# A change to a kernel

A Trainium2 kernel in Tile. Each change is traced through the code before it is run; then its result is given, and at the end why.

## The inputs

From the reference program:

~~~python
D_MODEL = 1024
BATCH = 1
SEQ = 256
DEPTH = 1
HEAD_DIM = 64
MIX_WIDTH = D_MODEL
WIDTH_A = MIX_WIDTH // 2
WIDTH_B = MIX_WIDTH - WIDTH_A
N_HEADS_A = WIDTH_A // HEAD_DIM
DIFF_V_DIM = 2 * HEAD_DIM
N_HEADS_B = WIDTH_B // DIFF_V_DIM
DILATED_PATTERNS = ((128, 1), (512, 4), (2048, 16))
D_FF = 2816
CONV_WIDTH = 3
NUM_BUCKETS = 32
MAX_DISTANCE = 2048
N_BIAS_HEADS = N_HEADS_A + N_HEADS_B
Q_BLOCK = 128
EPS = 1e-6
NEG = -1e30
PROJ_WIDTH = 3 * WIDTH_A + 2 * N_HEADS_B * 2 * HEAD_DIM + WIDTH_B
CTX_LEN = 256
GRID_W = 64
MIX_WIDTH_2 = D_MODEL
HY_WIDTH = MIX_WIDTH_2 // 2
HG_WIDTH = MIX_WIDTH_2 - HY_WIDTH
HG_HEADS = 4
HG_HEAD_DIM = HG_WIDTH // HG_HEADS
HY_ORDER = 2
HY_SHORT = 3
HY_BANDS = 16
HY_POS_DIM = 2 * HY_BANDS + 1
HY_FILTER_HIDDEN = 64
HY_DECAY_TARGET = 1e-2
HY_FAST_DECAY = 0.3
HY_SLOW_DECAY = 1.5
HY_WINDOW_SHIFT = 0.05
CHUNK = 64
N_EXPERTS = 16
CAPACITY_FACTOR = 2
EXPERT_FF = 2 * D_MODEL
IN_COLS = 3 * HY_WIDTH + 5 * HG_WIDTH
def setup_inputs(seed=0):
    out = dict(first_inputs(seed))
    for name, value in second_inputs(seed + 1).items():
        if name != "x":
            out[name + "_2"] = value
    return out
def setup_inputs(seed=0):
    import zlib
    import numpy as np
    out = dict(_drawn_inputs(seed))
    spreads = {}
    factors = {'norm1_g': 3.06,
     'q_norm_a': 7.298,
     'k_norm_a': 8.0,
     'q_norm_b': 6.647,
     'k_norm_b': 6.339,
     'lambda_k1': 7.873,
     'lambda_q2': 8.0,
     'lambda_k2': 8.0,
     'conv_b': 4.768,
     'ctx_2': 8.0,
     'c_ctx_2': 8.0,
     'ada_b_2': 3.243,
     'norm1_g_2': 3.586,
     'hy_conv_b_2': 8.0,
     'hy_freq1_2': 8.0,
     'hy_freq2_2': 8.0,
     'hy_norm_g_2': 6.25,
     'hg_lb_2': 8.0,
     'hg_norm_g_2': 8.0,
     'norm2_g_2': 6.467}
    for name, (base, spread) in spreads.items():
        noise = np.random.default_rng([zlib.crc32(name.encode()), seed]).standard_normal(out[name].shape)
        drawn = base * np.exp(spread * noise) if base else spread * noise
        out[name] = __import__('jax').numpy.asarray(drawn.astype(out[name].dtype))
    for name, factor in factors.items():
        out[name] = (out[name] * factor).astype(out[name].dtype)
    return out
~~~

## The kernel

This version passes the check below. Parts that the changes do not touch are left out, as marked.

~~~python
import math
from contextlib import ExitStack
import numpy as np
import concourse.bass as bass
import concourse.tile as tile
from concourse import mybir
F32 = mybir.dt.float32
F32R = mybir.dt.float32r
U8 = mybir.dt.uint8
I32 = mybir.dt.int32
AF = mybir.ActivationFunctionType
OP = mybir.AluOpType
PSUM = bass.MemoryType.PSUM
DRAM = bass.MemoryType.DRAM
D = 1024
S = 256
KT = D // 128
F1 = 2816
NE = 16
CAP = 32
FE = 2048
EPS = 1e-6
_VECS = [
# ... lines 24 to 28 left out
_HALF = ["q_norm_a", "k_norm_a", "q_norm_b", "k_norm_b"]
_PAD = ["lambda_q1", "lambda_k1", "lambda_q2", "lambda_k2",
        "hy_pos_b1_2", "hy_freq1_2", "hy_pos_b2_2", "hy_freq2_2"]
_VOFF = {}
# ... lines 33 to 36 left out
NV = _o
_BIG = ["x", "ctx_2", "w_ada", "w_in", "w_out", "w_up", "w_down", "ada_w_2", "w_in_2", "w_out_2",
        "router_w_2", "exp_w1_2", "exp_w3_2", "exp_w2_2", "rel_bias", "hy_pos_w1_2", "hy_pos_w2_2",
        "hy_pos_w3_2", "b_ada", "ada_b_2", "final_g_2"]
def _pack_vectors(inputs):
    cols = []
    for n, w in _VECS:
        cols.append(np.ascontiguousarray(inputs[n]).reshape(w, 128))
    for n in _HALF:
        v = np.ascontiguousarray(inputs[n]).reshape(64)
        cols.append(np.concatenate([v, v]).reshape(1, 128))
    for n in _PAD:
        v = np.ascontiguousarray(inputs[n]).reshape(64)
        cols.append(np.concatenate([v, np.zeros(64, np.float32)]).reshape(1, 128))
    return np.ascontiguousarray(np.concatenate(cols, axis=0).T)
def _constants():
    f32 = np.float32
# ... lines 54 to 66 left out
    iota = np.tile(np.arange(1, CAP + 1, dtype=f32)[None], (128, 1))
# ... lines 68 to 74 left out
    L = S
# ... lines 76 to 106 left out
def host_arrays(inputs):
    arrays = {"k_vecs": _pack_vectors(inputs)}
    for n in _BIG:
        a = np.ascontiguousarray(inputs[n])
        arrays[n] = a
    arrays.update(_constants())
    return {"in_" + k: v for k, v in arrays.items()}
def drive(main, *sides):
    done = [0] * len(sides)
    for i, f in enumerate(main):
        f()
        for j, (g, m) in enumerate(sides):
            while done[j] * len(main) < m * (i + 1):
                next(g, None)
                done[j] += 1
class Prog:
    NRAW, NW, NMB = 7, 14, 7
    def __init__(self, tc, A, out, es, dbg=None):
        self.tc, self.nc, self.A, self.out = tc, tc.nc, A, out
        self.dbg = dbg or (lambda name, ap: None)
        self.keep = es.enter_context(tc.tile_pool(name="keep", bufs=1))
        self.ring = es.enter_context(tc.tile_pool(name="ring", bufs=1))
        self.ps = es.enter_context(tc.tile_pool(name="ps", bufs=1, space=PSUM))
        self.dr = es.enter_context(tc.tile_pool(name="dr", bufs=1, space=DRAM))
        self.nl = 0
        self.sin = None
        self.pool_share = 3
    def raw(self, name="raw"):
        return self.ring.tile([128, 1024], F32, name=name, tag="raw", bufs=self.NRAW)
    def w(self, name):
        return self.cross.tile([128, 512], F32R, name=name, tag="w", bufs=self.NW)
    def hx(self, name, dt=F32):
        return self.cross.tile([128, 1024], dt, name=name, tag="hx", bufs=8)
    def cx(self, name, dt=F32):
        return self.cross.tile([128, 1024], dt, name=name, tag="cx", bufs=3)
    def s4(self, name, dt=F32):
        return self.sb.tile([128, 1024], dt, name=name, tag="s4", bufs=self.NS4)
    def s2(self, name, dt=F32, tag="s2"):
        return self.sb.tile([128, 512], dt, name=name, tag=tag, bufs=self.NS2[tag])
    def n2(self, name, dt=F32):
        return self.nb.tile([128, 512], dt, name=name, tag="n2", bufs=self.NN2)
    def s1(self, name, tag="s1"):
        return self.sb.tile([128, 256], F32, name=name, tag=tag, bufs=self.NS1[tag])
    def tiny(self, name, n):
        return self.nb.tile([128, n], F32, name=name, tag=name, bufs=2)
    def yx(self, name, dt=F32):
        return self.keep.tile([128, 1024], dt, name=name, tag="yx", bufs=4)
    def bank(self, tag, name, bufs=1):
        return self.ps.tile([128, 512], F32, name=name, tag=tag, bufs=bufs)
    def mm(self, name="mm"):
        return self.bank("mm", name, 2)
    def pj(self, name="pj"):
        return self.bank("pj", name, 2)
    def acc(self, name):
        return [self.bank(f"b{i}", name) for i in range(4)]
    def sub(self, l, x, r, eng=None):
        if eng is None:
            self.nl += 1
            eng = self.nc.gpsimd if self.nl % self.pool_share == 0 else self.nc.vector
        eng.tensor_tensor(out=l, in0=x, in1=r.bitcast(F32), op=OP.subtract)
    def split(self, x, r, l, eng=None):
        self.nc.scalar.activation(r, x, AF.Copy)
        self.sub(l, x, r, eng)
    def split_w(self, x):
        k = x.shape[1]
        r, l = (self.w(n).rearrange("p (k c) -> p k c", k=k) for n in ("wr", "wl"))
        self.split(x, r, l)
        return r, l
    def load_k8(self, w, c0):
        out = []
        for i in range(2):
            r3 = self.raw().rearrange("p (k c) -> p k c", k=4)
            self.nc.sync.dma_start(out=r3, in_=w.rearrange("(k p) c -> p k c", p=128)[:, 4 * i:4 * i + 4, c0:c0 + 256])
            out.append(r3)
        return out
    def proj_T(self, w, c0, hn, ps):
        mm = self.nc.tensor.matmul
        raws = self.load_k8(w, c0)
        for m in range(2):
            for i in range(2):
                wr, wl = self.split_w(raws[i][:, :, m * 128:m * 128 + 128])
                for j in range(4):
                    k = 4 * i + j
                    xr, xl = hn[k]
                    mm(ps[:, m, :], wr[:, j, :], xr, start=k == 0, stop=False)
                    mm(ps[:, m, :], wr[:, j, :], xl, start=False, stop=False)
                    mm(ps[:, m, :], wl[:, j, :], xr, start=False, stop=k == KT - 1)
    def proj_R(self, w, c0, hn, ps):
        mm = self.nc.tensor.matmul
        raws = self.load_k8(w, c0)
        ws = [self.split_w(raws[i // 2][:, 2 * (i % 2):2 * (i % 2) + 2, :]) for i in range(4)]
        for t in range(2):
            sl = slice(t * 128, t * 128 + 128)
            for k in range(KT):
                (wr, wl), j = ws[k // 2], k % 2
                xr, xl = hn[k]
                mm(ps[:, t, :], xr[:, sl], wr[:, j, :], start=k == 0, stop=False)
                mm(ps[:, t, :], xr[:, sl], wl[:, j, :], start=False, stop=False)
                mm(ps[:, t, :], xl[:, sl], wr[:, j, :], start=False, stop=k == KT - 1)
# ... lines 206 to 212 left out
        def mms(c, kk, part):
            wr, wl = part
            sl = slice(c % 4 * 128, c % 4 * 128 + 128)
            xr, xl = xs[kk]
            o = acc[c // 2][:, c % 2 * 256:c % 2 * 256 + 256]
            nc.tensor.matmul(o, wr[:, 0, sl], xr, start=first and kk == 0 and c % 2 == 0, stop=False)
            nc.tensor.matmul(o, wr[:, 0, sl], xl, start=False, stop=False)
            nc.tensor.matmul(o, wl[:, 0, sl], xr, start=False, stop=last and kk == 1 and c % 2 == 1)
# ... lines 221 to 232 left out
    def rsqrt_cols(self, x):
        v = self.nc.vector
        n = x.shape[1]
        y, a = self.tiny("ry", n), self.tiny("ra", n)
        v.tensor_scalar(y.bitcast(I32), x.bitcast(I32), 1, None, op0=OP.arith_shift_right)
        v.tensor_scalar(y.bitcast(I32), y.bitcast(I32), -1.0, float(0x5F3759DF), op0=OP.mult, op1=OP.add)
        for _ in range(3):
            v.scalar_tensor_tensor(a, y, -0.5, x, op0=OP.mult, op1=OP.mult)
            v.tensor_mul(a, a, y)
            v.scalar_tensor_tensor(y, a, 1.5, y, op0=OP.add, op1=OP.mult)
        return y
    def rsqrt(self, ms, y, a):
        nc = self.nc
        if self.sin is not None:
            with self.tc.issue_after(self.sin.ins):
                nc.scalar.preload_act_table_set("natural_log_exp_and_others")
                nc.scalar.activation(y, ms, AF.Ln, bias=self.eps)
            self.sin = None
        else:
            nc.scalar.activation(y, ms, AF.Ln, bias=self.eps)
        nc.scalar.activation(y, y, AF.Exp, scale=-0.5)
        nc.vector.scalar_tensor_tensor(a, ms, EPS, y, op0=OP.add, op1=OP.mult)
        nc.vector.scalar_tensor_tensor(a, a, -0.5, y, op0=OP.mult, op1=OP.mult)
        nc.vector.scalar_tensor_tensor(y, a, 1.5, y, op0=OP.add, op1=OP.mult)
        return y
    def squares(self, b, ms):
        nc = self.nc
        sq = self.n2("sq")
        nc.scalar.activation(sq, self.h[:, 2 * b:2 * b + 2, :].rearrange("p a b -> p (a b)"), AF.Square)
        if b < 3:
            nc.gpsimd.tensor_tensor(out=sq[:, :256], in0=sq[:, :256], in1=sq[:, 256:], op=OP.add)
        for j in range(1 if b < 3 else 2):
            nc.tensor.matmul(ms[:, :256], self.oD, sq[:, j * 256:j * 256 + 256], start=b == 0, stop=b == 3 and j == 1)
    def residual(self, acc, gate, logits=None):
        nc = self.nc
        ms = self.mm("ms")
        for b in range(4):
            for j in range(2):
                c = 2 * b + j
                nc.vector.scalar_tensor_tensor(self.h[:, c, :], acc[b][:, j * 256:j * 256 + 256], gate[:, c:c + 1],
                                               self.h[:, c, :], op0=OP.mult, op1=OP.add)
            self.squares(b, ms)
            if logits:
                for c in (2 * b, 2 * b + 1):
                    nc.tensor.matmul(logits[1][:NE, :S], logits[0][:, c, :], self.h[:, c, :], start=c == 0, stop=c == KT - 1)
        return ms
    def normed(self, ms, then=None):
        rs = self.n2("rs")
        self.rsqrt(ms[:, :256], rs[:, :256], rs[:, 256:])
        if then:
            then(rs[:, :256])
        for b in range(4):
            x = self.n2("xs").rearrange("p (a b) -> p a b", a=2)
            self.nc.vector.tensor_tensor(out=x, in0=self.h[:, 2 * b:2 * b + 2, :],
                                         in1=rs[:, None, :256].to_broadcast([128, 2, 256]), op=OP.mult)
            yield x
    def modulate(self, xs, a, b):
        nc = self.nc
        hn = []
        for p, x in enumerate(xs):
            if p % 2 == 0:
                r, l = self.hx("hr", F32R), self.hx("hl", F32R)
            o = p % 2 * 512
            for j in range(2):
                k = 2 * p + j
                sl = slice(o + j * 256, o + j * 256 + 256)
                nc.scalar.activation(r[:, sl], x[:, j, :], AF.Identity, bias=b[:, k:k + 1], scale=a[:, k:k + 1])
                nc.vector.tensor_scalar(x[:, j, :], x[:, j, :], a[:, k:k + 1], b[:, k:k + 1], op0=OP.mult, op1=OP.add)
                hn.append((r[:, sl], l[:, sl]))
            self.sub(l[:, o:o + 512], x.rearrange("p a b -> p (a b)"), r[:, o:o + 512],
                     nc.vector if p == 0 else nc.gpsimd)
        return hn
    def norm_part(self, of, gain, dst, i, extra=None, ps=None):
        nc = self.nc
        o, y, a = self.n2("no"), self.n2("rsy"), self.n2("rsa")
        nc.scalar.activation(o, of, AF.Square)
        ms = ps or self.bank("b2", "nms")
        nc.tensor.matmul(ms, self.o128, o, start=True, stop=True)
        y = self.rsqrt(ms, y, a)
        nc.vector.scalar_tensor_tensor(o, of, gain, y, op0=OP.mult, op1=OP.mult)
        if extra is not None:
            nc.vector.tensor_tensor(out=o, in0=o, in1=extra, op=OP.mult)
        r, l = (x[:, 512 * i:512 * i + 512] for x in dst)
        self.split(o, r, l, nc.vector)
        return [(r[:, j * 256:j * 256 + 256], l[:, j * 256:j * 256 + 256]) for j in range(2)]
    def ada(self, w, stat, bias, c0, n, cols):
        nc = self.nc
        ps = self.bank("b1", "ada")
        for k in range(KT):
            for i in range(n // 2):
                raw = self.raw()
                nc.sync.dma_start(out=raw, in_=w[k * 128:k * 128 + 128, c0 + i * 1024:c0 + i * 1024 + 1024])
                for g in range(2):
                    q = 32 * (2 * i + g)
                    nc.tensor.matmul(ps[q:q + 32, :], stat[:, k, :], raw[:, g * 512:g * 512 + 512],
                                     start=k == 0, stop=k == KT - 1)
            if k < KT - 1:
                yield
        self.ada_cols(ps, "b1", bias, c0, n, cols)
        yield
    def ada_cols(self, ps, tag, bias, c0, n, cols):
        nc = self.nc
        rows = self.n2("arow")[:32 * n]
        nc.vector.tensor_copy(rows, ps[:32 * n])
        tp = self.bank(tag, "adat", 2 if tag == "mm" else 1).rearrange("p (j r) -> p j r", j=4)
        for j in range(4):
            nc.tensor.transpose(tp[:, j, :32 * n], rows[:, j * 128:j * 128 + 128], self.ident[:32 * n, :32 * n])
        o = c0 // 128
        v4 = lambda x: x.rearrange("p (g j) -> p g j", g=n)
        for i, c in enumerate(cols):
            src = tp[:, :, :32 * n].rearrange("p j (g r) -> p g j r", g=n)[:, :, :, 16 * i]
            nc.vector.tensor_tensor(out=v4(c[:, o:o + 4 * n]), in0=src, in1=v4(self.v(bias, o, 4 * n)), op=OP.add)
    def ada_v(self, w, act, bias, c0, cols):
        nc = self.nc
        a = self.sb.tile([128, 1024], F32, name="adav", tag="adav", bufs=2)
        for k in range(KT):
            raw = self.raw()
            nc.sync.dma_start(out=raw, in_=w[k * 128:k * 128 + 128, c0:c0 + 1024])
            if k:
                nc.vector.scalar_tensor_tensor(a, raw, act[:, k:k + 1], a, op0=OP.mult, op1=OP.add)
            else:
                nc.vector.tensor_scalar(a, raw, act[:, 0:1], None, op0=OP.mult)
            if k < KT - 1:
                yield
        ps = self.mm("ada")
        for g in range(2):
            nc.tensor.matmul(ps[32 * g:32 * g + 32, :], self.one[:, :32], a[:, g * 512:g * 512 + 512],
                             start=True, stop=True)
        yield
        self.ada_cols(ps, "mm", bias, c0, 2, [cols])
        yield
    def silu_rep(self, cols, name):
        nc = self.nc
        n = len(cols)
        st = self.mid.tile([128, KT, 32], F32, name=name)
        acts = []
        for i, c in enumerate(cols):
            a = self.mid.tile([128, KT], F32, name=f"{name}c{i}")
            acts.append(a)
            nc.scalar.activation(a, c, AF.Silu)
            w = 32 // n
            nc.vector.tensor_copy(st[:, :, i * w:(i + 1) * w], a[:, :, None].to_broadcast([128, KT, w]))
        return st, acts[0]
    def scale_cols(self, g, sc, name):
        o = self.keep.tile([128, 8], F32, name=name)
        self.nc.vector.scalar_tensor_tensor(o, sc, 1.0, g, op0=OP.add, op1=OP.mult)
        return o
    def adas(self):
        A = self.A
        w1, w2 = A["in_w_ada"][0], A["in_ada_w_2"][0]
        yield from self.ada(w2, self.st2, "ada_b_2", 0, 4, [self.mod2, self.mod2c])
        yield from self.ada(w1, self.st1, "b_ada", 2048, 4, [self.mod1])
        yield from self.ada(w1, self.st1, "b_ada", 4096, 2, [self.mod1])
        yield from self.ada_v(w1, self.act1, "b_ada", 5120, self.mod1)
        for i in range(2, 6):
            yield from self.ada_v(w2, self.act2, "ada_b_2", i * 1024, self.mod2)
    def v(self, name, i=0, n=None):
        o = _VOFF[name] + i
        return self.vec[:, o:o + (n or 1)]
    def consts(self):
        nc, A, keep, cross = self.nc, self.A, self.keep, self.cross
        self.vec = keep.tile([128, NV], F32, name="vec")
        nc.sync.dma_start(out=self.vec, in_=A["in_k_vecs"])
        self.h = keep.tile([128, KT, S], F32, name="h")
        self.ident = keep.tile([128, 128], F32, name="ident")
        self.eps = keep.tile([128, 1], F32, name="eps")
        nc.vector.memset(self.eps, EPS)
        self.oD = keep.tile([128, 128], F32, name="oD")
        nc.vector.memset(self.oD, 1.0 / D)
        self.o128 = self.mid.tile([128, 128], F32, name="o128")
        nc.vector.memset(self.o128, 1.0 / 128)
        self.one = self.mid.tile([128, 128], F32, name="one")
        nc.vector.memset(self.one, 1.0)
        self.st1, self.act1 = self.silu_rep([self.v("c", 0, 8)], "st1")
        self.st2, self.act2 = self.silu_rep([self.v("c_2", 0, 8), self.v("c_ctx_2", 0, 8)], "st2")
        self.mod1 = keep.tile([128, 48], F32, name="mod1")
        self.mod2 = keep.tile([128, 48], F32, name="mod2")
        self.mod2c = keep.tile([128, 16], F32, name="mod2c")
        self.zT = self.s1("zT")
        nc.sync.dma_start(out=self.zT, in_=A["in_k_c2"][:, :256])
        self.w12 = self.s1("w12")
        nc.gpsimd.memset(self.w12, 0.0)
        nc.sync.dma_start(out=self.w12[0:33, 0:64], in_=A["in_hy_pos_w1_2"][0])
        nc.sync.dma_start(out=self.w12[0:64, 128:192], in_=A["in_hy_pos_w2_2"][0])
        self.w3 = [self.s4("w3") for _ in range(2)]
        for i in range(2):
            nc.gpsimd.memset(self.w3[i][64:128], 0.0)
        nc.sync.dma_start(out=self.ident, in_=A["in_k_c1"][:, :128])
        self.xrow = [self.hx("xrow") for _ in range(2)]
        for t in range(2):
            nc.sync.dma_start(out=self.xrow[t], in_=A["in_x"][0, t * 128:t * 128 + 128, :])
        for i in range(2):
            nc.sync.dma_start(out=self.w3[i][0:64], in_=A["in_hy_pos_w3_2"][0, :, i * 1024:i * 1024 + 1024])
        self.bd = self.sb.tile([128, 128], F32, name="bd")
        nc.sync.dma_start(out=self.bd, in_=A["in_k_c1"][:, 128:256])
    def consts_2(self):
        nc, A = self.nc, self.A
        self.win = self.s4("win")
        nc.sync.dma_start(out=self.win, in_=A["in_k_c2"][:, 256:1280])
    def consts_3(self):
        nc, A, cross = self.nc, self.A, self.cross
        self.lnc = self.sb.tile([128, 512], F32, name="lnc")
        nc.sync.dma_start(out=self.lnc, in_=A["in_k_c1"][:, 256:768])
    def dft(self):
        c2 = self.s4("c2")
        self.nc.sync.dma_start(out=c2, in_=self.A["in_k_c2"][:, 1280:])
        self.fc = c2[:, :512].rearrange("p (t c) -> p t c", t=2)
        self.fs = c2[:, 512:].rearrange("p (t c) -> p t c", t=2)
    def late_consts(self):
        nc, A, cross = self.nc, self.A, self.cross
        self.masks = self.mid.tile([128, 7, 128], U8, name="masks")
        mf = self.s4("mf")[:, :896]
        nc.sync.dma_start(out=mf, in_=A["in_k_masks"])
        nc.vector.tensor_copy(self.masks.rearrange("p a b -> p (a b)"), mf)
        self.zero = self.mid.tile([128, 256], F32, name="zero")
        nc.vector.memset(self.zero, 0.0)
        a0, a1 = self.v("hg_lb_2", 0, 8), self.v("hg_lb_2", 8, 8)
# ... lines 450 to 459 left out
        self.lb = self.mid.tile([128, 8], F32, name="lb")
        nc.vector.tensor_mul(self.lb, e0, e1)
        self.olb = self.mid.tile([128, 8], F32, name="olb")
        nc.vector.tensor_scalar(self.olb, self.lb, -1.0, 1.0, op0=OP.mult, op1=OP.add)
    def rel_bias_rows(self):
        nc, A = self.nc, self.A
        oh = self.s2("oh", tag="bias")[:32]
        nc.sync.dma_start(out=oh, in_=A["in_k_bucket"])
        rb = self.mid.tile([32, 12], F32, name="rb")
        nc.sync.dma_start(out=rb, in_=A["in_rel_bias"])
        ps = self.mm("rbps")
        nc.tensor.matmul(ps[:12, :], rb, oh, start=True, stop=True)
        sbt = self.s2("rbs", tag="bias")
        nc.vector.tensor_copy(sbt[:12], ps[:12])
        self.bias_d = self.dr.tile([12, 512], F32, name="bias_d")
        nc.sync.dma_start(out=self.bias_d, in_=sbt[:12])
    def x_in(self):
        nc = self.nc
        ms = self.bank("b0", "ms0")
        for b in range(4):
# ... lines 480 to 484 left out
            if b % 2:
                nc.scalar.activation(self.h[:, 2 * b:2 * b + 2, :], ps, AF.Copy)
            else:
                nc.vector.tensor_copy(self.h[:, 2 * b:2 * b + 2, :], ps)
# ... lines 489 to 493 left out
        nc.vector.tensor_scalar(a, ps, b, fr, op0=OP.add, op1=OP.mult)
# ... lines 495 to 506 left out
    def filters(self):
# ... lines 508 to 545 left out
        self.finv = self.mid.tile([128, 2, 4], F32, name="finv")
# ... lines 547 to 554 left out
        for o in range(2):
# ... lines 556 to 559 left out
            for f in range(2):
                fsl = slice(f * 128, f * 128 + 128)
                for m, src, dst in ((self.fc, sm, self.fA), (self.fs, df, self.fB)):
                    ps = self.bank("b0" if src is sm else "b3", "fsp")
                    for t in range(2):
                        nc.tensor.matmul(ps, m[:, t, fsl], src[:, t, :], start=t == 0, stop=t == 1)
                    nc.scalar.activation(dst[f][:, o, :], ps, AF.Copy)
            ps = self.bank("b0", "fny")
            for t in range(2):
# ... lines 569 to 571 left out
    def bias_tile(self, h):
        d = self.bias_d
        t = self.s2("bias", tag="bias")
        self.nc.sync.dma_start(out=t.rearrange("p (a b) -> p a b", a=2),
                               in_=bass.AP(tensor=d.tensor, offset=d.offset + 512 * h + 128,
                                           ap=[[1, 128], [-128, 2], [1, 256]]))
        return t
    def qk_norm(self, ps, gain, out, is_q):
        nc = self.nc
        pf = ps.rearrange("p a b -> p (a b)")
        x, y, a = (self.n2(n) for n in ("sq", "rsy", "rsa"))
        nc.scalar.activation(x, pf, AF.Square)
        ms = self.bank("b2", "qms")
        nc.tensor.matmul(ms, self.bd, x, start=True, stop=True)
        y = self.rsqrt(ms, y, a)
        if is_q:
            nc.vector.tensor_mul(x, pf, y)
            for e in range(2):
                pp = slice(64 * e, 64 * e + 64)
                o = out[pp, e::2, :].rearrange("p h (t q) -> p h t q", t=2)[:, :, :, ::-1]
                nc.scalar.activation(o, x[pp].rearrange("p (h t q) -> p h t q", h=2, t=2), AF.Copy)
        else:
            nc.vector.scalar_tensor_tensor(out.rearrange("p a b -> p (a b)"), pf, gain, y, op0=OP.mult, op1=OP.mult)
    def softmax_unit(self, qz, kT, bias, gain=None, prev=None):
        nc = self.nc
        ps = self.mm("sc")
# ... lines 598 to 601 left out
        for t in range(2):
            sl = slice(t * 256, t * 256 + 256)
            nc.vector.tensor_tensor_reduce(s[:, sl], ps[:, sl], bias[:, sl], -0.125, 3e38, OP.add, OP.min,
                                           mn[:, t:t + 1])
        for t in range(2):
            sl = slice(t * 256, t * 256 + 256)
            nc.scalar.activation(s[:, sl], s[:, sl], AF.Exp, bias=mn[:, t:t + 1], scale=-1.0,
                                 accum_out=sm[:, t:t + 1])
        nc.vector.reciprocal(ri, sm)
# ... lines 611 to 619 left out
    def probs_T(self, p):
        nc = self.nc
        pT = self.mm("pT").rearrange("p (a b) -> p a b", a=2)
        for t in range(2):
            for kt in range(2):
                cs = t * 256 + kt * 128
                nc.tensor.transpose(pT[:, kt, t * 128:t * 128 + 128], p[:, cs:cs + 128], self.ident)
        o = self.s2("pTs", tag="pT").rearrange("p (a b) -> p a b", a=2)
        v4 = lambda x: x.rearrange("p a (t q) -> p a t q", t=2)
        nc.scalar.activation(v4(o)[:, :, :, ::-1], v4(pT), AF.Copy)
        return o
    def attn_start(self):
        nc = self.nc
        self.qz, self.kT, self.V = {}, {}, {}
        self.gq = self.mid.tile([128, 2], F32, name="gq")
        for i, x in enumerate("ab"):
            nc.vector.tensor_mul(self.gq[:, i:i + 1], self.v("q_norm_" + x), self.v("k_norm_" + x))
        self.oT = []
    def attn_proj(self, s):
# ... lines 639 to 653 left out
        def vv(i):
            if i == 0:
                self.V[s] = self.s4("va").rearrange("p (t c) -> p t c", t=2)
            ps = self.pj("v").rearrange("p (t c) -> p t c", t=2)
            self.proj_R(w, base + 1024 + i * 256, self.hn, ps)
            self.late = nc.scalar.activation(self.V[s][:, :, i * 256:i * 256 + 256], ps, AF.Copy)
        return [lambda: qk(0, 1), lambda: qk(0, 0), lambda: vv(0),
                lambda: qk(1, 1), lambda: qk(1, 0), lambda: vv(1)]
    def attn_A(self):
# ... lines 663 to 665 left out
        for h in range(9):
            nxt = None
            if h < 8:
                bias = self.bias_tile(h)
                nc.gpsimd.tensor_tensor(out=bias, in0=bias, in1=self.lnc, op=OP.add)
                nxt = self.softmax_unit(self.qz[0, h // 4][:, h % 4, :], self.kT[0][:, h // 2, :], bias)
            if prev is not None:
                g = h - 1
# ... lines 674 to 687 left out
    def attn_B(self):
# ... lines 689 to 697 left out
        nlam = self.mid.tile([128, 1], F32, name="nlam")
# ... lines 699 to 701 left out
        sg = self.mid.tile([128, 1], F32, name="sg")
# ... lines 703 to 705 left out
        for u in range(9):
            nxt = None
            if u < 8:
                h, e = divmod(u, 2)
                if e == 0:
                    bias = self.bias_tile(8 + h)
                nxt = self.softmax_unit(self.qz[1, h // 2][:, 2 * (h % 2) + e, :], self.kT[1][:, h, :], bias,
                                        nlam if e else None, prev if e else None)
            if u and u % 2 == 0:
# ... lines 715 to 725 left out
    def out_proj(self, w, xs, gate, order=(0, 1, 2, 3), logits=None):
        acc = self.acc("wo")
        for n, i in enumerate(order):
            self.down(w, 2 * i, xs[2 * i:2 * i + 2], acc, n == 0, n == 3)
        return self.residual(acc, gate, logits)
    def ffn(self):
        nc = self.nc
        wu, wd = self.A["in_w_up"][0], self.A["in_w_down"][0]
        acc = self.acc("dn")
        us, xs = {}, {}
        def up(i, half):
            ps = self.pj("up").rearrange("p (a b) -> p a b", a=2)
            self.proj_T(wu, half * F1 + i * 256, self.hn, ps)
            u = self.s2("u").rearrange("p (a b) -> p a b", a=2)
            for m in range(2):
                ch = half * 22 + 2 * i + m
                nc.scalar.activation(u[:, m, :], ps[:, m, :], AF.Identity, bias=self.v("conv_b", ch),
                                     scale=self.v("conv_w", 44 + ch))
                nc.vector.scalar_tensor_tensor(u[:, m, 1:], ps[:, m, :S - 1], self.v("conv_w", ch), u[:, m, 1:],
                                               op0=OP.mult, op1=OP.add)
                nc.vector.scalar_tensor_tensor(u[:, m, :S - 1], ps[:, m, 1:], self.v("conv_w", 88 + ch),
                                               u[:, m, :S - 1], op0=OP.mult, op1=OP.add)
            us[half] = u.rearrange("p a b -> p (a b)")
            if half:
                self.last_silu = nc.scalar.activation(us[1], us[1], AF.Silu)
                nc.gpsimd.tensor_tensor(out=us[0], in0=us[0], in1=us[1], op=OP.mult)
                r, l = self.s2("ar", F32R), self.s2("al", F32R)
                self.split(us[0], r, l, nc.vector)
                xs[i] = [(r[:, j * 256:j * 256 + 256], l[:, j * 256:j * 256 + 256]) for j in range(2)]
        def dn(i):
            self.down(wd, 2 * i, xs.pop(i), acc, i == 0, i == 10)
        steps = []
        for i in range(12):
            if i < 11:
                steps += [lambda i=i: up(i, 0), lambda i=i: up(i, 1)]
            if i:
                steps.append(lambda i=i: dn(i - 1))
        return steps, acc
    def gates_from(self, ps, d, i, f, k):
        nc = self.nc
        sg = self.n2("sgm").rearrange("p (a b) -> p a b", a=2)
        nc.scalar.activation(sg, ps, AF.Sigmoid)
        for j in range(2):
            h = 4 * d + 2 * i + j
            nc.vector.tensor_scalar(f[:, 2 * i + j, :], sg[:, j, :], self.olb[:, h:h + 1], self.lb[:, h:h + 1],
                                    op0=OP.mult, op1=OP.add)
        nc.vector.tensor_scalar(k[:, 2 * i:2 * i + 2, :], f[:, 2 * i:2 * i + 2, :], -1.0, 1.0,
                                op0=OP.mult, op1=OP.add)
    v4 = staticmethod(lambda x: x.rearrange("p (h t) -> p h t", h=4))
    def hg_z(self, x, d, i, f, k):
        ps = self.pj("z").rearrange("p (a b) -> p a b", a=2)
        self.proj_T(self.A["in_w_in_2"][0], 2560 + 512 * d + 256 * i, x, ps)
        self.gates_from(ps, d, i, f, k)
    def hg_v(self, x, i, v):
        ps = self.pj("i").rearrange("p (t c) -> p t c", t=2)
        self.proj_R(self.A["in_w_in_2"][0], 2048 + 256 * i, x, ps)
        self.nc.scalar.activation(v[:, :, i * 256:i * 256 + 256], ps, AF.Copy, scale=128.0 ** -0.5)
    def context(self):
        nc, A, v4 = self.nc, self.A, self.v4
# ... lines 785 to 789 left out
        for t in range(2):
            ss = self.tiny("ss", 2)
            for h in range(2):
                junk = self.n2("nj")
                nc.scalar.activation(junk, cx[t][:, h * 512:h * 512 + 512], AF.Square, accum_out=ss[:, h:h + 1])
            m = self.tiny("ms1", 1)
# ... lines 796 to 800 left out
        for p in range(4):
# ... lines 802 to 804 left out
            o = p % 2 * 512
            x = self.n2("xs").rearrange("p (a b) -> p a b", a=2)
            for j in range(2):
                k = 2 * p + j
                sl = slice(o + j * 256, o + j * 256 + 256)
                for t in range(2):
                    nc.tensor.transpose(ps[:, j, t * 128:t * 128 + 128], cx[t][:, k * 128:k * 128 + 128], self.ident)
                nc.scalar.activation(r[:, sl], ps[:, j, :], AF.Identity, bias=b1x[:, k:k + 1], scale=g1x[:, k:k + 1])
                nc.vector.tensor_scalar(x[:, j, :], ps[:, j, :], g1x[:, k:k + 1], b1x[:, k:k + 1],
                                        op0=OP.mult, op1=OP.add)
# ... lines 815 to 817 left out
        V = self.cx("vc").rearrange("p (t c) -> p t c", t=2)
# ... lines 819 to 822 left out
        for d in range(2):
# ... lines 824 to 836 left out
            for t in range(2):
                ps = self.mm("kr")
                for h in range(4):
                    nc.tensor.transpose(ps[:, h * 128:h * 128 + 128], kc[:, h, t * 128:t * 128 + 128], self.ident)
                o = self.n2("krs")
                nc.scalar.activation(o, ps, AF.Copy)
                kr.append(o)
            st = self.mm("st")
# ... lines 845 to 848 left out
            so = self.mid.tile([128, 512], F32, name=f"S{d}")
# ... lines 850 to 852 left out
    def mix_proj(self):
# ... lines 854 to 856 left out
        def hyena_in(j, i):
# ... lines 858 to 862 left out
            for m in range(2):
# ... lines 864 to 866 left out
                p4 = ps[:, m, :].rearrange("p (r c) -> p r c", r=4)
                nc.scalar.activation(o, ps[:, m, :], AF.Identity, bias=self.v("hy_conv_b_2", ch),
                                     scale=self.v("hy_conv_w_2", 12 + ch))
                nc.vector.scalar_tensor_tensor(o4[:, :, 1:], p4[:, :, :63], self.v("hy_conv_w_2", ch),
# ... lines 871 to 873 left out
        def z(d, i):
            if i == 0:
                self.F[d], self.K[d] = v4(self.s4("fl")), v4(self.s4("kl"))
            self.hg_z(self.hn, d, i, self.F[d], self.K[d])
        def silu_T(c0, i, o):
            ps = self.pj("q").rearrange("p (a b) -> p a b", a=2)
            self.proj_T(w, c0 + 256 * i, self.hn, ps)
            s = self.n2("qs").rearrange("p (a b) -> p a b", a=2)
            self.last_sigmoid = nc.scalar.activation(s, ps, AF.Sigmoid)
            nc.vector.tensor_mul(o[:, 2 * i:2 * i + 2, :], ps, s)
        def q(i):
            if i == 0:
                self.q = v4(self.s4("q"))
            silu_T(1536, i, self.q)
        def vv(i):
            if i == 0:
                self.vl = self.s4("vl").rearrange("p (t c) -> p t c", t=2)
            self.hg_v(self.hn, i, self.vl)
        def g(i):
            if i == 0:
                self.sg = v4(self.s4("sg"))
            silu_T(3584, i, self.sg)
# ... lines 896 to 898 left out
    def long_conv(self, vT, order, x, eng):
        nc = self.nc
        vR = []
        for t in range(2):
            ps = self.bank(f"b{t}", "vR")
            for ct in range(4):
                nc.tensor.transpose(ps[:, ct * 128:ct * 128 + 128], vT[:, ct, t * 128:t * 128 + 128], self.ident)
            o = self.n2("vRs")
            nc.scalar.activation(o, ps, AF.Copy)
            vR.append(o)
        yield
        Y = []
        for f in range(2):
            fsl = slice(f * 128, f * 128 + 128)
            U = []
# ... lines 914 to 923 left out
            if f == 0:
                ny = self.n2("ny")[0:1, :]
                nc.vector.tensor_copy(ny, m2[0:1, :])
                nc.vector.memset(m2[0:1, :], 0.0)
# ... lines 928 to 934 left out
        for ct in range(4):
# ... lines 936 to 942 left out
            t1 = self.s1("lc")
            nc.scalar.activation(t1, ps[:, :256], AF.Copy, scale=self.finv[:, order, ct:ct + 1])
            nc.vector.scalar_tensor_tensor(t1, vT[:, ct, :], self.v("hy_bias_2", 4 * order + ct), t1,
                                           op0=OP.mult, op1=OP.add)
# ... lines 947 to 971 left out
    def scan(self):
# ... lines 973 to 975 left out
        AT = self.AT = [v4(self.s4("AT")) for _ in range(2)]
# ... lines 977 to 980 left out
        def scores(xk, xq):
            for t in range(2):
                ps = self.mm("A")
                for h in range(4):
                    sl = slice(t * 128, t * 128 + 128)
                    nc.tensor.matmul(ps[:, h * 128:h * 128 + 128], xk[:, h, sl], xq[:, h, sl], start=True, stop=True)
                yield t, ps.rearrange("p (h c) -> p h c", h=4)
        for t, ps in scores(ks, q):
            nc.scalar.activation(AT[t][:, :, t * 128:t * 128 + 128], ps, AF.Copy)
        yield
        blk = lambda x, b: x.rearrange("p h (n b) -> p (h n) b", b=2 * b)
        tf, tb = ff.rearrange("p h t -> p (h t)"), fb.rearrange("p h t -> p (h t)")
        for lev in range(8):
# ... lines 994 to 997 left out
            for dst, src, sl in ((xq, qf, hi), (xq, qb, lo), (xk, kf, lo), (xk, kb, hi)):
                nc.scalar.activation(blk(dst, b)[:, :, sl], blk(src, b)[:, :, sl], AF.Copy)
            if lev < 7:
                for t, ps in scores(xk, xq):
                    nc.vector.copy_predicated(AT[t][:, :, t * 128:t * 128 + 128],
                                              self.masks[:, lev, None, :].to_broadcast([128, 4, 128]), ps)
            else:
                for t in range(2):
# ... lines 1006 to 1009 left out
                    nc.scalar.activation(AT[t][:, :, (1 - t) * 128:(1 - t) * 128 + 128],
                                         ps.rearrange("p (h c) -> p h c", h=4), AF.Copy)
            tf2, tb2 = (x.rearrange("p (n c) -> p n c", c=2) for x in (tf, tb))
            bc = lambda x, i: x[:, :, i:i + 1].to_broadcast([128, n, b])
# ... lines 1014 to 1045 left out
    def router(self):
# ... lines 1047 to 1050 left out
        self.b2 = self.mod2[:, 24:32]
        rwb = self.n2("rwb")[:, :KT * NE]
        nc.vector.tensor_tensor(out=rwb.rearrange("p (k e) -> p k e", k=KT), in0=self.rw,
                                in1=self.b2[:, :, None].to_broadcast([128, KT, NE]), op=OP.mult)
        sm = self.tiny("rwbs", NE)
        nc.vector.tensor_reduce(sm, rwb.rearrange("p (k e) -> p e k", k=KT), mybir.AxisListType.X, OP.add)
        ps = self.pj("lb")
        nc.tensor.matmul(ps[:NE, :1], sm, self.one[:, :1], start=True, stop=True)
        self.lgb = self.keep.tile([NE, 1], F32, name="lgb")
# ... lines 1060 to 1062 left out
    def route(self, ms, lg):
        nc, A, mo = self.nc, self.A, self.mo
        a2, b2 = self.a2, self.b2
        zero = mo.tile([NE, S], F32, name="zero16")
        nc.vector.memset(zero, 0.0)
        lgs = self.s1("lgs")
        def logits(rs):
            nc.vector.tensor_tensor(out=lgs[:NE], in0=lg[:NE, :S], in1=rs[:NE], op=OP.mult)
            nc.vector.tensor_scalar(lgs[:NE], lgs[:NE], self.lgb, None, op0=OP.add)
# ... lines 1072 to 1092 left out
        m8 = mo.tile([NE, 8], F32, name="m8")
# ... lines 1094 to 1106 left out
        for p, x in enumerate(hm):
            for j in range(2):
                k = 2 * p + j
                nc.scalar.activation(x[:, j, :], x[:, j, :], AF.Identity, bias=b2[:, k:k + 1], scale=a2[:, k:k + 1])
        xr, xl = [], []
        for t in range(2):
            for hf in range(2):
                r, l = self.w("xsr"), self.w("xsl")
                ps = self.mm("rps")
                for j in range(4):
                    k = 4 * hf + j
                    nc.tensor.transpose(ps[:, j * 128:j * 128 + 128], hm[k // 2][:, k % 2, t * 128:t * 128 + 128],
                                        self.ident)
                nc.scalar.activation(r, ps, AF.Copy)
                nc.vector.tensor_tensor(out=l, in0=ps, in1=r.bitcast(F32), op=OP.subtract)
                xr.append(r)
# ... lines 1123 to 1125 left out
        self.gt = mo.tile([128, 2, NE, CAP], F32, name="gt")
# ... lines 1127 to 1133 left out
        def gather(k):
# ... lines 1135 to 1142 left out
            if k % 2:
                nc.scalar.activation(self.xg[k], ps, AF.Copy)
            else:
                nc.vector.tensor_copy(self.xg[k], ps)
        return gather
    def stream(self):
        while True:
            for f, n, m in ((self.raw, 2, self.NRAW // 2), (self.hx, 2, 4), (self.cx, 2, 1), (self.mwb, 1, self.NMB),
                            (self.wq, 4, 3)):
                for _ in range(m):
                    yield [f("mw") for _ in range(n)]
    def mwb(self, name):
        return self.mo.tile([128, 2048], F32, name=name, tag="mwb", bufs=self.NMB)
    def wq(self, name):
        return self.cross.tile([128, 512], F32, name=name, tag="w", bufs=self.NW)
    def load(self, src):
        out = []
        for x in next(self.tiles):
            n = x.shape[1] // 512
            a = src(len(out), n)
            o = x.rearrange("p (k d) -> p k d", k=a.shape[1]) if len(a.shape) == 3 else x
            self.nc.sync.dma_start(out=o, in_=a)
            out += [x[:, i * 512:i * 512 + 512] for i in range(n)]
        return out
    def moe(self, gather):
        nc, A = self.nc, self.A
        self.tiles = self.stream()
        mm = nc.tensor.matmul
        def combine(st, ysb, h, e):
            for t in range(2):
                mm(out[t][h], st[:, t * 128:t * 128 + 128], ysb, start=e == 0, stop=e == NE - 1)
        for e in range(NE):
# ... lines 1175 to 1184 left out
            if e == 0:
                out = [[self.bank(f"b{2 * h + t}", "mo") for h in range(2)] for t in range(2)]
            sa, ac = self.n2("msa"), self.n2("mac")
            nc.scalar.activation(sa, ps[0], AF.Silu)
            nc.vector.tensor_mul(ac, sa, ps[1])
            tp = self.mm("mt")
            for j in range(4):
                nc.tensor.transpose(tp[:, j * 128:j * 128 + 128], ac[:, j * 128:j * 128 + 128], self.ident)
            at = self.n2("mat")
            nc.vector.tensor_copy(at, tp)
            sp = self.mm("msp")
# ... lines 1196 to 1200 left out
            st = self.s1("mst")
            nc.scalar.activation(st, sp[:, :S], AF.Copy)
            w2 = A["in_exp_w2_2"][0, e].rearrange("(k p) d -> p k d", p=128)
            def fc2(yp, kt, rhs):
                g, j = divmod(kt, 4)
                mm(yp[32 * j:32 * j + 32, :], at[:, j * 128 + g * 32:j * 128 + g * 32 + 32], rhs,
                   start=kt < 4, stop=kt >= 12)
            if e < NE - 1:
                yp = [self.mm("my0"), self.mm("my1")]
                for c in range(8):
                    def src(q, n):
                        k = 2 * c + q // 2
                        if n == 1:
                            return w2[:, k, q % 2 * 512:q % 2 * 512 + 512]
                        return w2[:, k] if n == 2 else w2[:, k:k + 2]
                    w = self.load(src)
                    for q in range(4):
                        fc2(yp[q % 2], 2 * c + q // 2, w[q])
                ysb = [self.n2("mys0"), self.n2("mys1")]
                nc.scalar.activation(ysb[0], yp[0], AF.Copy)
                nc.vector.tensor_copy(ysb[1], yp[1])
                for h in range(2):
                    combine(st, ysb[h], h, e)
            else:
                for h in range(2):
                    yp = self.mm(f"my{h}")
                    for c in range(4):
                        w = self.load(lambda q, n: w2[:, 4 * c + q:4 * c + q + n, h * 512:h * 512 + 512])
                        for q in range(4):
                            fc2(yp, 4 * c + q, w[q])
                    ysb = self.n2(f"mys{h}")
                    nc.scalar.activation(ysb[:, :256], yp[:, :256], AF.Copy)
                    nc.vector.tensor_copy(ysb[:, 256:], yp[:, 256:])
                    combine(st, ysb, h, e)
# ... lines 1235 to 1237 left out
    def rows_back(self):
# ... lines 1239 to 1247 left out
        fgd = A["in_final_g_2"]
        self.fg = self.hx("fg")
        nc.sync.dma_start(out=self.fg, in_=bass.AP(tensor=fgd.tensor, offset=fgd.offset, ap=[[0, 128], [1, D]]))
        tp = self.mm("g4t")
        nc.tensor.transpose(tp[:8, :128], self.mod2[:, 40:48], self.ident)
        g8 = mo.tile([8, 128], F32, name="g8")
        nc.vector.tensor_copy(g8, tp[:8, :128])
        d = self.dr.tile([8, 128], F32, name="gated")
        nc.sync.dma_start(out=d, in_=g8)
        self.g4 = self.hx("g4")
        nc.sync.dma_start(out=self.g4, in_=bass.AP(tensor=d.tensor, offset=d.offset, ap=[[0, 128], [1, D]]))
        self.fss = mo.tile([128, 4], F32, name="fss")
    def finish(self, h, out):
        nc = self.nc
        hs = slice(h * 512, h * 512 + 512)
        for t in range(2):
            x = self.hrow[t][:, hs]
            tmp = self.n2("res")
            nc.vector.tensor_mul(tmp, out[t][h], self.g4[:, hs])
            (nc.vector if h else nc.gpsimd).tensor_tensor(out=x, in0=x, in1=tmp, op=OP.add)
            nc.scalar.activation(tmp, x, AF.Square, accum_out=self.fss[:, 2 * t + h:2 * t + h + 1])
            if h == 0:
                nc.gpsimd.tensor_tensor(out=x, in0=x, in1=self.fg[:, hs], op=OP.mult)
        if h == 0:
            return
        for t in range(2):
            m = self.tiny("fm", 1)
            nc.vector.tensor_add(m, self.fss[:, 2 * t:2 * t + 1], self.fss[:, 2 * t + 1:2 * t + 2])
            nc.vector.tensor_scalar(m, m, 1.0 / D, EPS, op0=OP.mult, op1=OP.add)
            rs = self.rsqrt_cols(m)
            nc.scalar.activation(self.hrow[t][:, :512], self.hrow[t][:, :512], AF.Copy, scale=rs)
            nc.vector.scalar_tensor_tensor(self.hrow[t][:, hs], self.hrow[t][:, hs], rs, self.fg[:, hs],
                                           op0=OP.mult, op1=OP.mult)
            nc.sync.dma_start(out=self.out[0, t * 128:t * 128 + 128, :], in_=self.hrow[t])
    def build(self):
        A, tc, nc = self.A, self.tc, self.nc
        pool = lambda n: tc.tile_pool(name=n, bufs=1, reuse_waits="tile")
        self.rw = self.keep.tile([128, KT, NE], F32, name="rw")
        self.iota = self.keep.tile([128, CAP], F32, name="iota")
        self.NN2, self.NS1 = 6, {"s1": 5}
        with pool("cross") as self.cross:
            self.nb = self.cross
            with pool("mid") as self.mid:
                with pool("attn") as self.sb:
                    self.NS4, self.NS2 = 8, {"bias": 2, "sp": 4, "pT": 2}
                    self.consts()
                    flt = self.filters()
                    next(flt)
                    next(flt)
                    ada0 = self.ada(A["in_w_ada"][0], self.st1, "b_ada", 0, 4, [self.mod1])
                    next(ada0)
                    next(ada0)
                    ms = self.x_in()
                    xs = list(self.normed(ms))
                    self.consts_2()
                    for i in range(6):
                        next(ada0)
                        if i in (1, 3):
                            next(flt)
                        if i == 3:
                            self.dft()
                    g1 = self.scale_cols(self.v("norm1_g", 0, 8), self.mod1[:, 8:16], "g1c")
                    self.hn = self.modulate(xs, g1, self.mod1[:, 0:8])
                    self.attn_start()
                    adas = self.adas()
                    pa = self.attn_proj(0)
                    drive(pa[:1], (flt, 1))
                    self.rel_bias_rows()
                    self.consts_3()
                    drive(pa[1:], (flt, 3), (adas, 6))
                    drive(self.attn_proj(1), (self.attn_A(), 9), (adas, 9))
                    self.late_consts()
                    ctx = self.context()
                    next(ctx)
                    drive([lambda: next(ctx)] * 3, (self.attn_B(), 9), (adas, 9))
                    ms = self.out_proj(A["in_w_out"][0], self.oT, self.mod1[:, 16:24])
                    self.dbg("h1", self.h)
                with pool("ffn") as self.sb:
                    self.NS2 = {"s2": 8}
                    g2 = self.scale_cols(self.v("norm2_g", 0, 8), self.mod1[:, 32:40], "g2c")
                    self.hn = self.modulate(self.normed(ms), g2, self.mod1[:, 24:32])
                    next(ctx)
                    next(ctx)
                    steps, acc = self.ffn()
                    drive(steps[:2], (ctx, 1))
                    drive(steps[2:], (adas, 45))
                    ms = self.residual(acc, self.mod1[:, 40:48])
                    with tc.issue_after(self.last_silu.ins):
                        nc.scalar.preload_act_table_set("natural_log_exp_and_others")
                    self.dbg("hb1", self.h)
                with pool("mix") as self.sb:
                    self.NS4, self.NS2, self.NS1 = 11, {"m": 5}, {"s1": 3}
                    self.dft()
                    c3 = self.s4("c3")
                    nc.sync.dma_start(out=c3, in_=A["in_k_c3"])
                    self.ic = c3[:, :512].rearrange("p (t c) -> p t c", t=2)
                    self.isn = c3[:, 512:].rearrange("p (t c) -> p t c", t=2)
                    g3 = self.scale_cols(self.v("norm1_g_2", 0, 8), self.mod2[:, 8:16], "g1d")
                    self.hn = self.modulate(self.normed(ms), g3, self.mod2[:, 0:8])
                    next(ctx)
                    next(ctx)
                    P = self.mix_proj()
                    self.yh, self.yg = [], []
                    hy = self.hyena()
                    drive(P["z"], (ctx, 1))
                    drive(P["zb"] + P["v"])
                    drive(P["q"] + P["x1"], (hy, 3))
                    scan = self.scan()
                    self.router()
                    drive(P["g"] + P["i"], (hy, 5), (scan, 5))
                    with tc.issue_after(self.last_sigmoid.ins):
                        nc.scalar.preload_act_table_set("natural_log_exp_and_others")
                    drive(P["x2"], (scan, 4))
                    so = self.scan_out()
                    next(so)
                    next(hy)
                    next(so)
                    for _ in hy:
                        pass
                    lg = self.pj("lg")
                    ms = self.out_proj(A["in_w_out_2"][0], self.yh + self.yg, self.mod2[:, 16:24],
                                       (2, 3, 0, 1), (self.rw, lg))
                    self.dbg("x2", self.h)
            with pool("moe") as self.mo:
                self.sb = self.mo
                self.NS1 = {"s1": 4}
                self.moe(self.route(ms, lg))
def program(tc, A, out, dbg=None):
    with ExitStack() as es:
        Prog(tc, A, out, es, dbg).build()
def kernel(**inputs):
    import concourse.bacc as bacc
    from concourse.bass_utils import run_bass_kernel_spmd
    nc = bacc.Bacc("TRN2", target_bir_lowering=False, num_devices=1)
    arrays = host_arrays(inputs)
    A = {n: nc.dram_tensor(n, a.shape, mybir.dt.from_np(a.dtype), kind="ExternalInput").ap()
         for n, a in arrays.items()}
    out = nc.dram_tensor("out_0_dram", (1, S, D), F32, kind="ExternalOutput").ap()
    with tile.TileContext(nc) as tc:
        program(tc, A, out)
    r = run_bass_kernel_spmd(nc, [arrays], core_ids=[0])
    return r.results[0]["out_0_dram"]
~~~

## The check

Each version is built for the chip and then run in the instruction-level simulator with its race detector on. The run must end, and the outputs must be finite and agree with the reference within bounds. A version can fail by a data race, a semaphore race, a deadlock, NaN or inf, wrong values, a read of memory that it has not written, or a refusal by the build. The simulator fills memory that was never written with NaN and refuses most reads of bytes that still belong to an earlier tile. Tile gives a tile its slot at its first write; tiles of one tag take their slots in the order in which the code first writes them, while other ready work may be reordered; a deadlock over slots is found when the kernel is built.

## Change 1, to the kernel above

~~~diff
--- before.py
+++ after.py
@@ -328,12 +328,14 @@
                                      start=k == 0, stop=k == KT - 1)
             if k < KT - 1:
                 yield
-        self.ada_cols(ps, "b1", bias, c0, n, cols)
+        self.ada_cols(self.ada_rows(ps, n), "b1", bias, c0, n, cols)
         yield
-    def ada_cols(self, ps, tag, bias, c0, n, cols):
-        nc = self.nc
+    def ada_rows(self, ps, n):
         rows = self.n2("arow")[:32 * n]
-        nc.vector.tensor_copy(rows, ps[:32 * n])
+        self.nc.scalar.activation(rows, ps[:32 * n], AF.Copy)
+        return rows
+    def ada_cols(self, rows, tag, bias, c0, n, cols):
+        nc = self.nc
         tp = self.bank(tag, "adat", 2 if tag == "mm" else 1).rearrange("p (j r) -> p j r", j=4)
         for j in range(4):
             nc.tensor.transpose(tp[:, j, :32 * n], rows[:, j * 128:j * 128 + 128], self.ident[:32 * n, :32 * n])
@@ -359,8 +361,9 @@
             nc.tensor.matmul(ps[32 * g:32 * g + 32, :], self.one[:, :32], a[:, g * 512:g * 512 + 512],
                              start=True, stop=True)
         yield
-        self.ada_cols(ps, "mm", bias, c0, 2, [cols])
+        rows = self.ada_rows(ps, 2)
         yield
+        self.ada_cols(rows, "mm", bias, c0, 2, [cols])
     def silu_rep(self, cols, name):
         nc = self.nc
         n = len(cols)
@@ -1330,7 +1333,7 @@
                     next(ctx)
                     steps, acc = self.ffn()
                     drive(steps[:2], (ctx, 1))
-                    drive(steps[2:], (adas, 45))
+                    drive(steps[2:], (adas, 46))
                     ms = self.residual(acc, self.mod1[:, 40:48])
                     with tc.issue_after(self.last_silu.ins):
                         nc.scalar.preload_act_table_set("natural_log_exp_and_others")
~~~

### Trace

1. Diff, in order.
   - `ada`: the tail call becomes `self.ada_cols(self.ada_rows(ps, n), "b1", ...)`. It touches bank tag "b1" and pool tag "n2".
   - `ada_rows` is new. It allocates `n2("arow")[:32*n]` and fills it from `ps[:32*n]` with `nc.scalar.activation(..., AF.Copy)`, where `nc.vector.tensor_copy` stood before.
   - `ada_cols` now takes `rows` instead of `ps`; its transposes and adds are unchanged.
   - `ada_v`: `ada_rows(ps, 2)` sits between the two last yields, and `ada_cols` moves behind the last yield. It touches tag "mm" (2 slots), "n2" (6 slots), and the time at which `mod1`/`mod2` are written.
   - `build`: the ffn drive pulls `adas` 46 times instead of 45.

2. Is the new ScalarE copy legal? Input `ps[:32 * n]` is fp32 PSUM, with n = 4 (128 partitions) or n = 2 (64), starting at partition 0. Output is an fp32 SBUF tile of [128, 512], cut the same way. The Trainium skill's PSUM page gives ScalarE reads of PSUM in any dtype at element alignment. The shapes agree: [128,512] to [128,512], or [64,512] to [64,512].

3. Is every byte of `ps[:32*n]` written? In `ada`, `q = 32 * (2 * i + g)` with i in range(n // 2) and g in 0..1: for n = 4, q = 0, 32, 64, 96; for n = 2, q = 0, 32. Each matmul fills 32 rows by 512 columns, over k = 0..7, with start at k = 0 and stop at k = 7. `ada_rows` follows k = 7 in code. In `ada_v`, g = 0, 1 fills rows 0..63, and `ada_rows(ps, 2)` reads 64 rows. Nothing unwritten is read.

4. Does AF.Copy disturb the activation tables? The kernel preloads `natural_log_exp_and_others` after certain instructions, and the new Copy may land on either side of such a preload. The ScalarE page says cheap functions such as copy appear in every set as filler. The Copy therefore finds its entry whichever set is active, and its value is the fp32 number itself.

5. Is the order in `ada` kept with one "b1" slot? The argument `self.ada_rows(ps, n)` is evaluated before the body of `ada_cols` runs, so the ACT copy comes before `tp = self.bank(tag, "adat", 1)`. The first transpose into `tp` takes the slot once `ps` is released, after the copy. For its input the copy needs only the matmuls, so no cycle forms over the one "b1" slot itself; its "n2" slot is looked at in the next step. The order of first writes on "b1" and "n2" is the same as before in `ada`; only the engine of one write differs.

6. Could the ACT copy of `arow` be stuck behind ACT work that needs its result? The tight spot is `ada0`: `xs = list(self.normed(ms))` holds four "n2" tiles until `modulate`, and `modulate` needs `mod1`, hence `arow`. Of six slots, four are held by `xs`, and `rs` is released once the four multiplies finish. Then `arow` has a slot among the remaining two. The `modulate` activations come later in code and cannot be ready before `mod1` is written. The filter helpers' left-out lines may use "n2", but their order relative to `arow` is unchanged here. `issue_after(self.sin.ins)` adds edges only to the instructions inside its block, and the new Copy is not among them. No cycle shows.

7. How many pulls does `adas` need? `ada` yields 7 times for k = 0..6, plus one at the end: 8. Three of them give 24. `ada_v` yields 7 times, then after the matmuls, then after `ada_rows`: 9. Five of them (mod1 once, i = 2..5) give 45. The total is 69 yields, and the last `ada_cols` runs only on pull 70. The drives give 6 + 9 + 9 = 24 before the ffn, then 46: 70 in all. The last pull ends the generator, and `next(g, None)` absorbs that.

8. Does `drive` really deliver 46? `steps` holds 22 up calls and 11 dn calls, 33 in all; `steps[2:]` is 31. At i = 0: 0*31 < 46, 1*31 < 46, 62 < 46 false, so 2 pulls. At i = 15: 46*16 = 736, and pulls stop at done = 24 (744). At i = 30: 46*31 = 1426, and done stops at 46 exactly. The last `ada_cols` is therefore traced before `self.residual`.

9. Are the modulation columns written before use? The three `ada` calls finish at pull 24, before `out_proj` reads `mod1[:, 16:24]` and `modulate` reads 24:40; they still run `ada_cols` before their final yield. The first `ada_v` (c0 5120, columns 40:48) runs `ada_cols` on ffn pull 10, well before the residual reads `self.mod1[:, 40:48]`. For i = 2..5 the columns 16:24, 24:32, 32:40, 40:48 of `mod2` land on ffn pulls 19, 28, 37 and 46. Their printed readers (`out_proj` with 16:24, `router` with 24:32, `rows_back` with 40:48) sit in the mix or moe phases. Nothing reads early.

10. Does the delayed `ada_cols` collide over "mm"? Within ffn pulls: pull 8 writes `ps` ("mm" slot 0), pull 9 copies it, pull 10 writes `adat` (slot 1) and then begins the next `ada_v` with its raw load and `adav`. Pull 17 writes the next `ps` in slot 0, whose reader ran at pull 9. Printed ffn code uses `pj` and b0..b3, and the residual takes `mm("ms")` after pull 46, in the slot of the last `ps`, already copied. A left-out line in `down` taking "mm" would merely queue between two finished accumulations.

11. Can `arow` lose its slot between pulls 9 and 10? `rows` is a Python reference to one tile; its release depends on all its readers, the four transposes included. Between the two pulls the printed `up` uses "s2" and "w" tiles only, and a later "n2" tile would take another of the six slots. The slot cannot be handed over before the transposes.

12. Does the pool lifetime hold? `adav` comes from `self.sb`; the first `ada_v` starts at pull 25, inside "ffn", and the last finishes there. `arow` is in `cross`, `ident` in `keep`, `one` in `mid`, all still open.

13. Weighing. No fault was found. The riskiest new access is the last `ada_cols`, moved behind the final yield, whose `mod2[:, 40:48]` would stay unwritten without an extra pull; `drive(steps[2:], (adas, 46))` closes it, with 24 + 46 = 70. The forecast is that the version passes.

Verdict before the run: it passes the check (chance of passing: 95 in 100).

### Result

The version passed the check.

## Why change 1 passed

A near version produced NaN or inf:

~~~text
NonfiniteError: g4t_10737 has 1024 nan elements, 100%
~~~

From that version to this one:

~~~diff
--- before.py
+++ after.py
@@ -1334,5 +1334,5 @@
                     steps, acc = self.ffn()
                     drive(steps[:2], (ctx, 1))
-                    drive(steps[2:], (adas, 45))
+                    drive(steps[2:], (adas, 46))
                     ms = self.residual(acc, self.mod1[:, 40:48])
                     with tc.issue_after(self.last_silu.ins):
~~~

The weak point is the generator's length. `ada_v` yields seven times in its loop, once after its matmuls and once after `rows = self.ada_rows(ps, 2)`: nine. Its `self.ada_cols(rows, "mm", bias, c0, 2, [cols])` now stands behind the last yield. `adas` yields 3 × 8 from `ada` and 5 × 9 from `ada_v`, 69 in all, so the final `ada_cols` runs only on pull 70. The drives before the ffn give 6 + 9 + 9 = 24, and `drive(steps[2:], (adas, 46))` gives the other 46.

The near version has 45 there, 69 pulls in all. The generator then stays suspended at its last yield, and the `ada_cols` for c0 = 5120 of `ada_b_2` is never traced. That call alone fills `mod2[:, 40:48]`. `rows_back` transposes exactly these columns, `nc.tensor.transpose(tp[:8, :128], self.mod2[:, 40:48], self.ident)`, into the bank tile named `g4t`. The message counts 1024 NaN elements, 100%: 8 × 128, the whole transpose. The rule, given with the check, is that the simulator fills memory never written with NaN.

For the earlier `ada_v` runs the next pull both finishes the old `ada_cols` and starts the next run, so only the last needed the extra pull.

The trace in hindsight. The forecast was right. Steps 7 to 9 decided it: 69 yields, 24 + 46 = 70 pulls, and `mod2[:, 40:48]` on ffn pull 46. The near version's NaN confirms that count.

Step 11 is false in "uses "s2" and "w" tiles only": `up` calls `proj_T`, whose `load_k8` takes "raw" tiles, and `self.pj("up")` takes a "pj" bank. None of these is "n2", so its conclusion about `arow` stands.

Step 6 leaned on left-out filter lines and step 10 on left-out lines of `down`; the pass settles for the build and the simulator that neither deadlocks. It settles nothing about the chip.

To carry over. When work in a generator moves behind its last yield, count all yields and all pulls by the drivers: the moved work of the last run needs one pull more than there are yields, or the columns it writes stay unwritten.
